# A change to a kernel

A Trainium2 kernel in Tile for eight cores. Each change is traced through the code before it is run; then its result is given, and at the end why.

## The inputs

From the reference program:

~~~python
D_MODEL = 1024
BATCH = 1
SEQ = 256
DEPTH = 4
N_MIXERS = 3
GRID_W = 64
FFN_HIDDEN = -(-8 * D_MODEL // (3 * 256)) * 256
RMS_EPS = 1e-6
LRU_WIDTH = D_MODEL
LRU_HEADS = 8
LRU_BLOCK = LRU_WIDTH // LRU_HEADS
LRU_CONV_W = 4
LRU_C = 8.0
NA_HEADS = 16
NA_HEAD_DIM = D_MODEL // NA_HEADS
NA_WIN_ROWS = 8
NA_WIN_COLS = 16
NEG_INF = -1e30
SC_CONV_W = 3
kernel_name = 'hybrid_lru_natten_shortconv_encoder'
_drawn_inputs = setup_float32
def setup_float32(seed: int = 0) -> dict:
    key = jax.random.key(0)
    ks = jax.random.split(key, 20)
    n_a = (DEPTH + 2) // 3
    n_b = (DEPTH + 1) // 3
    n_c = DEPTH // 3
    f32 = jnp.float32
    def nrm(k, shape, s):
        return jax.random.normal(k, shape, f32) * s
    u = jax.random.uniform(ks[12], (n_a, 2, LRU_WIDTH), f32, 0.9, 0.999)
    p = u ** (1.0 / LRU_C)
    lru_lambda = jnp.log(p) - jnp.log1p(-p)
    return {
        'x': nrm(ks[0], (BATCH, SEQ, D_MODEL), 1.0),
        'c': nrm(ks[1], (BATCH, D_MODEL), 1.0),
        'ada_w': nrm(ks[2], (DEPTH, D_MODEL, 6 * D_MODEL), D_MODEL ** -0.5),
        'ada_b': nrm(ks[3], (DEPTH, 6 * D_MODEL), 0.01),
        'norm_g': 1.0 + nrm(ks[4], (DEPTH, 4, D_MODEL), 0.05),
        'ffn_w_gu': nrm(ks[5], (DEPTH, D_MODEL, 2 * FFN_HIDDEN), D_MODEL ** -0.5),
        'ffn_w_down': nrm(ks[6], (DEPTH, FFN_HIDDEN, D_MODEL), FFN_HIDDEN ** -0.5),
        'lru_w_in': nrm(ks[7], (n_a, D_MODEL, 2 * LRU_WIDTH), D_MODEL ** -0.5),
        'lru_conv_w': nrm(ks[8], (n_a, LRU_CONV_W, LRU_WIDTH), LRU_CONV_W ** -0.5),
        'lru_conv_b': nrm(ks[9], (n_a, LRU_WIDTH), 0.01),
        'lru_gate_w': nrm(ks[10], (n_a, 2, 2, LRU_HEADS, LRU_BLOCK, LRU_BLOCK), LRU_BLOCK ** -0.5),
        'lru_gate_b': nrm(ks[11], (n_a, 2, 2, LRU_WIDTH), 0.01),
        'lru_lambda': lru_lambda,
        'lru_w_out': nrm(ks[13], (n_a, LRU_WIDTH, D_MODEL), LRU_WIDTH ** -0.5),
        'na_w_qkv': nrm(ks[14], (n_b, D_MODEL, 3 * D_MODEL), D_MODEL ** -0.5),
        'na_rpb': nrm(ks[15], (n_b, NA_HEADS, 2 * NA_WIN_ROWS - 1, 2 * NA_WIN_COLS - 1), 0.02),
        'na_w_o': nrm(ks[16], (n_b, D_MODEL, D_MODEL), D_MODEL ** -0.5),
        'sc_w_in': nrm(ks[17], (n_c, D_MODEL, 3 * D_MODEL), D_MODEL ** -0.5),
        'sc_conv_w': nrm(ks[18], (n_c, SC_CONV_W, D_MODEL), SC_CONV_W ** -0.5),
        'sc_w_out': nrm(ks[19], (n_c, D_MODEL, D_MODEL), D_MODEL ** -0.5),
    }
def setup_float32(seed=0):
    import zlib
    import numpy as np
    out = dict(_drawn_inputs(seed))
    spreads = {}
    factors = {'lru_conv_b': 4.549, 'lru_gate_b': 23.604, 'na_rpb': 8.0}
    for name, (base, spread) in spreads.items():
        noise = np.random.default_rng([zlib.crc32(name.encode()), seed]).standard_normal(out[name].shape)
        drawn = base * np.exp(spread * noise) if base else spread * noise
        out[name] = __import__('jax').numpy.asarray(drawn.astype(out[name].dtype))
    for name, factor in factors.items():
        out[name] = (out[name] * factor).astype(out[name].dtype)
    return out
def setup_inputs():
    return {k: jnp.asarray(v).astype(jnp.bfloat16) for k, v in setup_float32(0).items()}
~~~

## The kernel

This version passes the check below. Parts that the changes do not touch are left out, as marked.

~~~python
import concourse.bass as bass
from concourse import mybir
from concourse.masks import make_identity
BF = mybir.dt.bfloat16
F32 = mybir.dt.float32
A = mybir.AluOpType
AF = mybir.ActivationFunctionType
AX = mybir.AxisListType
ALL = ("core_a", "core_b", "hbm")
G8 = [list(range(8))]
D = 1024
T = 256
FH = 2816
FC = FH // 8
FT = (128, 128, 96)
EPS = 1e-6
NEG = -1e30
def input_shard_spec():
    return {
        "ada_w": (None, None, ALL),
        "ffn_w_down": (None, ALL, None),
        "lru_conv_w": (None, None, ALL),
# ... lines 23 to 34 left out
SYNC = mybir.DependencyInfo(mybir.DependencyClass.Sync, mybir.DependencyReason.DATA)
NOSYNC = mybir.DependencyInfo(mybir.DependencyClass.NoSync, mybir.DependencyReason.DATA)
def bcast(ap, n):
    return ap.unsqueeze(1).broadcast_to([ap.shape[0], n, ap.shape[1]])
def kernel(tc, ins, outs):
# ... lines 40 to 42 left out
    with tc.manual_schedule(), tc.sbuf_pool(name="w", bufs=1) as wp, tc.sbuf_pool(name="b", bufs=1) as bp, \
            tc.sbuf_pool(name="t", bufs=1) as tp, \
            tc.psum_pool(name="ps", bufs=1) as pp, tc.tile_pool(name="dr", bufs=1, space=bass.MemoryType.DRAM) as dp:
        def after(inst, dep):
            if dep is not None:
                tc.add_manual_dep(inst.ins, dep.ins.name, SYNC, reason="order")
            return inst
        act = nc.scalar.activation
        table = nc.scalar.preload_act_table_set
        def ps_mm():
            return pp.tile([128, 512], F32, name="psmm", tag="mm", bufs=2)
        def ps_gu():
            return pp.tile([128, 512], F32, name="psgu", tag="gu", bufs=3)
        def ps_st():
            return pp.tile([128, 512], F32, name="psst", tag="st", bufs=2)
# ... lines 58 to 63 left out
        pace = [None]
        def load(dst, src):
            return after(nc.sync.dma_start(dst, src), pace[0])
        def load_ada(i, hs=range(4)):
            if 0 in hs:
                ada[i] = wp.tile([128, 8, 768], BF, name="ada", tag="ada", bufs=2)
            for h in hs:
                load(ada[i][:, 2 * h:2 * h + 2, :],
                     ins["ada_w"][i, 256 * h:256 * h + 256, :].rearrange("(k p) c -> p k c", p=128))
        def load_cols(name, src, ncomp, width, order=None):
            t = wp.tile([128, 8, ncomp, width], BF, name=name)
            for j in order or range(ncomp):
                load(t[:, :, j, :],
                     src[:, bass.ds(pid * width + j * (src.shape[1] // ncomp), width)].rearrange("(k p) c -> p k c", p=128))
            return t
        def load_wout(name, src):
            t = wp.tile([128, 8, 128], BF, name=name)
            load(t[:], src.rearrange("(p k) c -> p k c", k=8))
            return t
        def load_down(i):
            t = wp.tile([128, 3, D], BF, name=f"down{i}")
            load(t[:, 0:2, :], ins["ffn_w_down"][i, 0:256, :].rearrange("(k p) c -> p k c", p=128))
            load(t[0:96, 2, :], ins["ffn_w_down"][i, 256:352, :])
            return t
        def load_gates(j):
            t = wp.tile([128, 4, 128], BF, name=f"gw{j}")
            load(t[:], ins["lru_gate_w"][j].rearrange("d g o k c -> k (d g o) c"))
            return t
        def load_gu(i, cs=range(2)):
            if gu[i] is None:
                gu[i] = wp.tile([128, 8, 2, FC], BF, name=f"gu{i}")
            for c in cs:
                load(gu[i][:, :, c, :], ins["ffn_w_gu"][i][:, bass.ds(pid * FC + c * FH, FC)].rearrange("(k p) c -> p k c", p=128))
        crow = wp.tile([8, 128], BF, name="crow")
# ... lines 98 to 100 left out
        win[0] = wp.tile([128, 8, 2, 128], BF, name="win0")
        def load_win0(c, hs=(0, 1)):
            for h in hs:
                load(win[0][:, 4 * h:4 * h + 4, c, :],
                     ins["lru_w_in"][0][512 * h:512 * h + 512, bass.ds(pid * 128 + c * 1024, 128)].rearrange("(k p) c -> p k c", p=128))
        xrow = tp.tile([128, 2, D], BF, name="xrow", tag="m4a")
        for h in range(2):
            load(xrow[:, h, :], ins["x"][0, h * 128:(h + 1) * 128, :])
        ngr = wp.tile([128, 128], BF, name="ngr")
        nc.sync.dma_start(ngr[:], ins["norm_g"].rearrange("i n (k p) -> (i n k) p", p=128))
        abr = wp.tile([96, 2, 128], BF, name="abr")
        nc.sync.dma_start(abr[:], ins["ada_b"].rearrange("i (t p) -> (i t) p", p=128).rearrange("(h q) p -> q h p", h=2))
        load_win0(1, (0,))
        lamr = wp.tile([4, 128], BF, name="lamr")
        nc.scalar.dma_start(lamr[:], ins["lru_lambda"].rearrange("n d c -> (n d) c"))
        small = wp.tile([13, 128], BF, name="small")
# ... lines 117 to 119 left out
        gbrow = wp.tile([1, 8, 128], BF, name="gbrow")
        nc.scalar.dma_start(gbrow[:], ins["lru_gate_b"].rearrange("n d g c -> (n d g) c").unsqueeze(0))
        ident = wp.tile([128, 128], BF, name="ident")
        make_identity(nc, ident[:])
        identf = wp.tile([128, 128], F32, name="identf")
        make_identity(nc, identf[:])
        ones = wp.tile([128, 512], BF, name="ones")
        nc.vector.memset(ones[:], 1.0)
        eps = wp.tile([128, 1], F32, name="eps")
        nc.vector.memset(eps[:], EPS)
        q25 = wp.tile([128, 1], F32, name="q25")
        nc.vector.memset(q25[:], 0.25)
        od = wp.tile([128, 128], BF, name="od")
        nc.vector.memset(od[:], 1.0 / D)
        e3 = wp.tile([128, 3, 3], BF, name="e3")
        m3t = wp.tile([128, 3, 8, 3], BF, name="m3t")
        nc.vector.memset(e3[:], 0.0)
        nc.vector.memset(m3t[:], 0.0)
        for j in range(3):
            nc.vector.memset(e3[:, j, j:j + 1], 1.0)
            nc.vector.memset(m3t[:, j, :, j], 1.0 / D)
        m3 = wp.tile([24, 3, 128], BF, name="m3")
        cpad = wp.tile([128, T + 4], BF, name="cpad")
        nc.vector.memset(cpad[:], 0.0)
        amask = wp.tile([128, 64], BF, name="amask")
        nc.gpsimd.memset(amask[:], 0.0)
        for half in range(2):
            v = amask[half * 64:half * 64 + 64]
            nc.gpsimd.affine_select(out=v[:, 16:64], in_=v[:, 16:64], compare_op=A.is_ge, fill=NEG,
                                    base=7 - 16, pattern=[[-1, 48]], channel_multiplier=1)
            nc.gpsimd.affine_select(out=v[:, 0:48], in_=v[:, 0:48], compare_op=A.is_ge, fill=NEG,
                                    base=8, pattern=[[1, 48]], channel_multiplier=-1)
        rpad = wp.tile([64, 14, 128], BF, name="rpad")
        nc.gpsimd.memset(rpad[:], 0.0)
        def fill(n, p, dep=None):
            for _ in range(n):
                after(nc.tensor.matmul(p[:, 0:512], ones[:, 0:128], ones[:, 0:512], start=True, stop=True), dep)
        def tr_rows(dst, src, n, eng=None):
            pt = pp.tile([128, 128], BF, name="ptr", tag="gu", bufs=3)
            nc.tensor.transpose(pt[:, 0:n], src, ident[0:n, 0:n])
            if eng:
                act(dst, pt[:, 0:n], AF.Copy)
            else:
                nc.vector.tensor_copy(dst, pt[:, 0:n])
        sm = wp.tile([128, 13], F32, name="sm")
        cact = wp.tile([128, 8], BF, name="cact")
        lam = wp.tile([128, 4], F32, name="lam")
        pfill = ps_mm()
        pcr = pp.tile([128, 128], BF, name="ptr", tag="gu", bufs=3)
# ... lines 169 to 171 left out
        spl = wp.tile([128, 4], F32, name="spl")
        sph = wp.tile([128, 4], F32, name="sph")
        nl = wp.tile([128, 4], F32, name="nl")
        tr_rows(lam[:], lamr[:], 4)
        fill(4, pfill)
        nc.vector.tensor_scalar(out=nl[:], in0=lam[:], scalar1=-1.0, scalar2=None, op0=A.mult)
        nc.vector.tensor_max(spl[:], nl[:], lam[:])
        act(spl[:], spl[:], AF.Exp, scale=-1.0)
        act(spl[:], spl[:], AF.Ln, bias=1.0)
        table("abs_reciprocal_sqrt_and_small")
        nc.vector.tensor_scalar(out=nl[:], in0=nl[:], scalar1=0.0, scalar2=None, op0=A.max)
        nc.vector.tensor_add(spl[:], spl[:], nl[:])
        nc.vector.tensor_scalar(out=sph[:], in0=spl[:], scalar1=-4.0, scalar2=None, op0=A.mult)
        ng = wp.tile([128, 128], F32, name="ng")
        adab = wp.tile([128, 192], F32, name="adab")
        cdiag = wp.tile([128, 11, 128], BF, name="cdiag")
        def small_vectors():
            tr_rows(ng[:], ngr[:], 128, "a")
            for h in range(2):
                tr_rows(adab[:, 96 * h:96 * h + 96], abr[:, h, :], 96, "a")
        def mask_rows():
            pm3 = pp.tile([24, 3, 128], BF, name="pm3", tag="mm", bufs=2)
            for j in range(3):
                nc.tensor.transpose(pm3[:, j, :], m3t[:, j].rearrange("p a b -> p (a b)"), ident[:])
            act(m3[:], pm3[:], AF.Copy)
        def conv_diag(js):
            for j in js:
                col = j if j < 8 else 10 + j - 8
                nc.gpsimd.tensor_scalar(out=cdiag[:, j, :], in0=ident[:], scalar1=sm[:, col:col + 1], scalar2=None, op0=A.mult)
        H = T // 2
        hrecv = [[bp.tile([128, 8, H], BF, name=f"hrecv{i}{h}") for h in range(2)] for i in range(2)]
        mrecv = [bp.tile([128, 8, T], BF, name=f"mrecv{i}") for i in range(2)]
        srecv = [bp.tile([8, T], BF, name=f"srecv{i}") for i in range(2)]
        qrecv = [bp.tile([24, T], BF, name=f"qrecv{i}") for i in range(2)]
        orecv = [bp.tile([128, 8, 128], BF, name=f"orecv{h}") for h in range(2)]
        drecv = [bp.tile([48, 128], F32, name=f"drecv{i}") for i in range(4)]
        xr = bp.tile([128, 8, T], BF, name="xr")
        xo = bp.tile([128, T], F32, name="xo")
        xob = bp.tile([128, T], BF, name="xob")
        q0 = bp.tile([128, T], BF, name="q0")
        nb = wp.tile([128, 2, 2, T], BF, name="nb")
        with tc.collective(replica_groups=G8, sems=56,
                           shared_outs=[*[t[:] for p in hrecv for t in p], *[t[:] for t in mrecv],
                                        *[t[:] for t in srecv], *[t[:] for t in qrecv], *[t[:] for t in orecv],
                                        *[t[:] for t in drecv]]) as cc:
            st = K()
            st.sem = 0
            st.hb = 0
            st.mb = 0
            def xchg(dst, src, **pat):
                s = cc.sems[st.sem]
                st.sem += 1
                inc = cc.remote_dma_broadcast_einops(dst, src, remote_sem=s, **pat)
                trig = cc.last_trigger
                cc.wait_inc(s, inc, acquire=[dst])
                return trig
            def gap(more, behind):
                if more:
                    pace[0] = behind
                    more()
            mods = [None] * 4
            biases = {}
            def mods_a(i, ks=range(8), pm=None):
                if pm is None:
                    pm = ps_st() if i else pp.tile([128, 8], F32, name="pmod", tag="ms", bufs=1)
                for k in ks:
                    for t in range(6):
                        st.mods_mm = nc.tensor.matmul(pm[:, t:t + 1], ada[i][:, k, t * 128:(t + 1) * 128], cact[:, k:k + 1],
                                         start=(k == 0 and t == 0), stop=(k == 7), skip_group_check=True)
                return pm
            def mods_mc(pm):
                mc = tp.tile([128, 6], F32, name="mc")
                act(mc[:], pm[:, 0:6], AF.Copy)
                return mc
            def mods_t(mc):
                pt = pp.tile([6, 128], F32, name="pmt", tag="ms", bufs=1)
                nc.tensor.transpose(pt[:], mc[:], identf[:])
                mt = tp.tile([6, 128], F32, name="mt")
                st.mt = act(mt[:], pt[:], AF.Copy)
                return mt
            def mods_b(i, mc):
                mt = mods_t(mc)
                xchg(drecv[i][:], mt[:], repeat="R t f -> S (R t) f")
            def mods_c_mm(i):
                pc = pp.tile([128, 48], F32, name="pmc", tag="ms", bufs=1)
                nc.tensor.transpose(pc[:], drecv[i][:], identf[0:48, 0:48])
                return pc
            def mods_c(i, pc):
                m = wp.tile([128, 48], F32, name=f"mod{i}")
                nc.vector.tensor_add(m[:], pc[:], adab[:, i * 48:(i + 1) * 48])
                o = K()
                ngv = lambda n: ng[:, (i * 4 + n) * 8:(i * 4 + n) * 8 + 8]
                o.sh = wp.tile([128, 2, 8], BF, name=f"sh{i}")
                o.a = wp.tile([128, 2, 8], F32, name=f"a{i}")
                gp = wp.tile([128, 2, 8], F32, name=f"gp{i}")
                nc.vector.tensor_copy(o.sh[:], m[:].rearrange("p (z s k) -> p z s k", z=2, s=3)[:, :, 0, :])
                for z in range(2):
                    nc.vector.scalar_tensor_tensor(out=o.a[:, z, :], in0=m[:, 24 * z + 8:24 * z + 16], scalar=1.0,
                                                   in1=ngv(2 * z), op0=A.add, op1=A.mult)
                for z in range(2):
                    nc.vector.tensor_mul(gp[:, z, :], m[:, 24 * z + 16:24 * z + 24], ngv(2 * z + 1))
                o.g = wp.tile([128, 2], F32, name=f"g{i}")
                nc.vector.tensor_copy(o.g[:], gp[:, :, bass.ds(pid, 1)].rearrange("p z o -> p (z o)"))
                mods[i] = o
            def fold_bias(i, z, ts=None, pb=None):
                w = gu[i] if z else win[i]
                tiles = [(c, 0, 128) for c in range(w.shape[2])]
                if z:
# ... lines 280 to 282 left out
                if pb is None:
                    pb = pp.tile([128, 8], F32, name="pb", tag="ms", bufs=1)
# ... lines 285 to 292 left out
                b = wp.tile([128, n], F32, name=f"bias{i}{z}")
                biases[i, z] = b
                nf = min(n, 4)
                def copies():
                    act(b[:, 0:nf], pb[:, 0:nf], AF.Copy)
                    if z:
                        act(b[0:96, 4:6], pb[0:96, 4:6], AF.Copy)
                return copies
            def fold_scale(i, z, eng, ks):
                w = gu[i] if z else win[i]
                for k in ks:
                    sc = mods[i].a[:, z, k:k + 1]
                    if eng == "a":
                        act(w[:, k], w[:, k], AF.Copy, scale=sc)
                    else:
                        (nc.gpsimd if eng == "p" else nc.vector).tensor_scalar(out=w[:, k], in0=w[:, k], scalar1=sc,
                                                                               scalar2=None, op0=A.mult)
            def rstd_of(sums, name, dtype=BF):
                r = tp.tile([128, T], dtype, name=name, bufs=2)
                act(r[:], sums, AF.Abs_reciprocal_sqrt, bias=eps[:])
                return r
            def colsum(dst, src, **k):
                nc.tensor.matmul(dst, ones[:, 0:1], src, start=True, stop=True, **k)
            def head(i, z):
                r = K()
                r.P, r.Q = ps_gu(), ps_gu()
                w = gu[i] if z else win[i]
                o = (0, 1) if z or i == 1 else (1, 0) if i == 3 else (1, 2)
                r.main = [(w, o[0], 0), (w, o[1], T)]
                r.last = None
                if not z and i in (1, 2):
                    r.V = ps_gu()
                    r.last = (w, 2 if i == 1 else 0)
                return r
            def half_sum(lhs, recv, f=0, between=None):
                pms = [ps_st(), ps_st()]
                fill(f, pms[0])
                for h in range(2):
                    if h and between:
                        between()
                    for k in range(8):
                        nc.tensor.matmul(pms[h][:, 0:H], lhs(k), recv[h][:, k, :], start=(k == 0), stop=(k == 7))
                return pms
            def in_mm(w, c, lo, sz, dst, ks=range(8)):
                for k in ks:
                    nc.tensor.matmul(dst, w[:, k, c, lo:lo + sz], xr[:, k, :], start=(k == 0), stop=(k == 7))
            def finish(i, z, sums, ni, nz, loads, pre, nxt_table, mid=None, nfill=(0, None), post=None, hook=None):
                b = st.mb
# ... lines 341 to 343 left out
                def p_part(ks):
                    for q in ks:
                        k = q
                        for n, (w, c, lo) in enumerate(r.main):
                            nc.tensor.matmul(r.P[:, lo:lo + T], w[:, k, c, 0:128], xr[:, k, :], start=(q + n == 0), stop=(q == 7),
                                             skip_group_check=True)
                        if r.last:
                            w, c = r.last
                            nc.tensor.matmul(r.V[:, 0:T], w[:, k, c, 0:128], xr[:, k, :], start=(q == 0), stop=(q == 7),
                                             skip_group_check=True)
                p_part(range(pre))
                p2 = ps_mm()
                fill(nfill[0], p2, nfill[1])
                pms = sums(lambda: p_part(range(pre, pre + 1)))
                pre += 1
                if hook:
                    hook()
                mg = tp.tile([128, T], BF, name="mg")
                sqm = tp.tile([128, T], BF, name="sqm")
                p1 = ps_mm()
                s1 = tp.tile([1, T], BF, name="s1")
                for h in range(2):
                    hs = slice(h * H, h * H + H)
                    if h:
                        act(sqm[:, hs], pms[h][:, 0:H], AF.Square)
                    last = nc.vector.tensor_scalar(out=mg[:, hs], in0=pms[h][:, 0:H], scalar1=o.g[:, z:z + 1], scalar2=None, op0=A.mult)
                    if not h:
                        act(sqm[:, hs], pms[h][:, 0:H], AF.Square)
                    if h:
                        colsum(p1[0:1, 0:T], sqm[:])
                        act(s1[:], p1[0:1, 0:T], AF.Copy)
                        xchg(srecv[b][:], s1[:], repeat="R p f -> S (R p) f")
                    xchg(mrecv[b][:, :, hs], mg[:, hs], repeat="R p f -> S p R f")
                gap(loads[1], last)
                sqg = tp.tile([128, T], BF, name="sqg")
                mx = tp.tile([128, T], BF, name="mx")
                act(sqg[:], mg[:], AF.Square)
                nc.vector.scalar_tensor_tensor(out=mx[:], in0=mg[:], scalar=2.0, in1=xob[:], op0=A.mult, op1=A.mult)
                p_part(range(pre, 8))
                if post:
                    post()
                def q_part(h, ks, ns=(0, 1)):
                    hs = slice(h * H, h * H + H)
                    for n in ns:
                        w, c, lo = r.main[n]
                        for k in ks:
                            nc.tensor.matmul(r.Q[:, lo + h * H:lo + h * H + H], w[:, k, c, 0:128], mrecv[b][:, k, hs],
                                             start=(h + n + k == 0), stop=(k == 7), skip_group_check=True)
                nc.tensor.matmul(p2[0:3, 0:T], e3[:, 0, :], q0[:], start=True, stop=False)
                nc.tensor.matmul(p2[0:3, 0:T], e3[:, 1, :], mx[:], start=False, stop=False)
                nc.tensor.matmul(p2[0:3, 0:T], e3[:, 2, :], sqg[:], start=False, stop=True)
                s3 = tp.tile([3, T], BF, name="s3")
                nc.vector.tensor_copy(s3[:], p2[0:3, 0:T])
                xchg(qrecv[b][:], s3[:], repeat="R p f -> S (R p) f")
                r.Pc = tp.tile([128, 2, T], BF, name="Pc", tag="m2c")
                act(r.Pc[:].rearrange("p a t -> p (a t)"), r.P[:], AF.Copy)
                q_part(0, range(4))
                pr = ps_mm()
                pace[0] = nc.tensor.matmul(pr[:, 0:T], od[0:8, :], srecv[b][:], start=True, stop=True)
                r.rm = rstd_of(pr[:, 0:T], "rm", BF)
                loads[2]()
                q_part(0, range(4, 8))
                if mid:
                    mid()
                if nz or ni < 3:
                    q_part(1, range(8))
                else:
                    q_part(1, range(8), (0,))
                    r.q_rest = lambda: q_part(1, range(8), (1,))
                r.t = tp.tile([128, 8, T], BF, name="t")
                def last_q():
                    w, c = r.last
                    for k in range(8):
                        nc.tensor.matmul(r.V[:, T:2 * T], w[:, k, c, 0:128], mrecv[b][:, k, :], start=False, stop=(k == 7),
                                         skip_group_check=True)
                def stats_v(e=nc.vector):
                    r.v = tp.tile([24, 2, T], BF, name="v")
                    e.tensor_mul(r.v[:, 0, :], qrecv[b][:], r.rm[0:24, :])
                    e.tensor_mul(r.v[:, 1, :], r.v[:, 0, :], r.rm[0:24, :])
                def stats_mm():
                    r.prx = ps_mm()
                    nc.tensor.matmul(r.prx[:, 0:T], m3[:, 0, :], qrecv[b][:], start=True, stop=False)
                    for j in range(2):
                        nc.tensor.matmul(r.prx[:, 0:T], m3[:, j + 1, :], r.v[:, j, :], start=False, stop=(j == 1))
                def stats_rx():
                    r.rx = rstd_of(r.prx[:, 0:T], "rx")
                    if nxt_table:
                        table(nxt_table)
                def x_new(qs, e=nc.vector):
                    kss = [slice(2 * q, 2 * q + 2) for q in qs]
                    for n in range(len(kss) + 1):
                        if n < len(kss):
                            ks = kss[n]
                            e.tensor_mul(r.t[:, ks, :], mrecv[b][:, ks, :], bcast(r.rm[:], 2))
                        if n:
                            ks = kss[n - 1]
                            e.tensor_add(xr[:, ks, :], xr[:, ks, :], r.t[:, ks, :])
                def own(part):
                    if part == 0:
                        r.to = tp.tile([128, T], BF, name="to")
                        nc.gpsimd.tensor_mul(r.to[:], mg[:], r.rm[:])
                        nc.gpsimd.tensor_add(xo[:], xo[:], r.to[:])
                    else:
                        nc.gpsimd.tensor_copy(xob[:], xo[:])
                        nc.gpsimd.tensor_mul(q0[:], xo[:], xo[:])
                r.z = tp.tile([128, 2, T], BF, name="z", tag="m2b")
                def comb(cs, hs=slice(0, T), parts=(0, 1)):
                    n = cs.stop - cs.start
                    Q = r.Q[:].rearrange("p (a t) -> p a t", a=2)[:, cs, hs]
                    if 0 in parts:
                        nc.vector.tensor_mul(r.z[:, cs, hs], Q, bcast(r.rm[:, hs], n))
                    if 1 in parts:
                        nc.vector.tensor_add(r.z[:, cs, hs], r.z[:, cs, hs], r.Pc[:, cs, hs])
                def comb_last(dst):
                    return [lambda: nc.vector.tensor_mul(dst, r.V[:, T:2 * T], r.rm[:]),
                            lambda: nc.vector.tensor_add(dst, dst, r.V[:, 0:T]),
                            lambda: nc.vector.tensor_mul(dst, dst, r.rx[:])]
                r.last_q, r.stats_v, r.stats_mm, r.stats_rx, r.x_new, r.own, r.comb, r.comb_last = \
                    last_q, stats_v, stats_mm, stats_rx, x_new, own, comb, comb_last
                return r
            def out_proj(i, hid, nxt, pre, late, nfill=(0, None), post=None, hook=None):
                b = st.hb
                st.hb ^= 1
                for h in range(2):
                    last = hid(h)
                    xchg(hrecv[b][h][:], st.hid[:, h * H:h * H + H], repeat="R (a b) f -> S (R a) b f", sizes={"b": 8})
                gap(nxt[0], last)
                if i != 2:
                    table("abs_reciprocal_sqrt_and_small")
                late()
                return finish(i, 0, lambda f: half_sum(lambda k: wout[i][:, k, :], hrecv[b], 0, f), i, 1, nxt, pre, "silu_and_others", nfill=nfill, post=post, hook=hook)
            def lru(i, j, r, nxt):
                first = i == 0
                bias = biases[i, 0]
                xb = tp.tile([128, T], BF, name="xb", tag="xb")
                ybf = tp.tile([128, T], BF, name="ybf", tag="xb")
                if first:
                    nc.vector.tensor_mul(xb[:], r.px[:, 0:256], r.rx[:])
                else:
                    r.stats_v()
                    r.comb(slice(0, 1))
# ... lines 485 to 487 left out
                    nc.vector.tensor_mul(xb[:], r.z[:, 0, :], r.rx[:])
                nc.vector.tensor_scalar(out=cpad[:, 2:2 + T], in0=xb[:], scalar1=bias[:, 1:2], scalar2=None, op0=A.add)
                pgs = [ps_mm() for _ in range(2)]
                pc = ps_st()
                for g in range(2):
                    for d in range(2):
                        nc.tensor.matmul(pgs[g][:, d * T:(d + 1) * T], gbrow[:, j * 4 + d * 2 + g, :], ones[0:1, 0:T],
                                         start=(d == 0), stop=False, skip_group_check=True)
                if first:
                    fill(1, pc)
# ... lines 498 to 502 left out
                y = tp.tile([128, T], F32, name="y", tag="y")
                if not first:
                    r.comb(slice(1, 2))
                xc = tp.tile([128, T], BF, name="xc")
                nc.vector.tensor_scalar(out=xc[:], in0=pc[:, 0:T], scalar1=sm[:, 8 + j:9 + j], scalar2=None, op0=A.add)
                if not first:
                    nc.vector.tensor_mul(ybf[:], r.z[:, 1, :], r.rx[:])
                    nc.vector.tensor_scalar(out=y[:], in0=ybf[:], scalar1=bias[:, 0:1], scalar2=None, op0=A.add)
                    pb = fold_bias(i, 1, range(3))
                th = tp.tile([128, 2, 2, T], F32, name="th", tag="m4a")
                for g in range(2):
                    for d in range(2):
                        nc.tensor.matmul(pgs[g][:, d * T:(d + 1) * T], gw[j][:, d * 2 + g, :], xc[:], start=False, stop=True,
                                         skip_group_check=True)
                if first:
                    r.py_mm(range(4, 8))
                    nc.vector.tensor_mul(ybf[:], r.py[:, 0:256], r.rx[:])
                    nc.vector.tensor_scalar(out=y[:], in0=ybf[:], scalar1=bias[:, 0:1], scalar2=None, op0=A.add)
                u = tp.tile([128, T], F32, name="yu")
                ue = nc.vector if first else nc.gpsimd
                ue.tensor_mul(u[:], y[:], y[:])
                ue.tensor_scalar(out=u[:], in0=u[:], scalar1=0.044715, scalar2=1.0, op0=A.mult, op1=A.add)
                ue.tensor_mul(u[:], u[:], y[:])
                av = tp.tile([128, 2, T], F32, name="av", tag="m2b")
                a2 = tp.tile([128, 2, T], F32, name="a2", tag="m2a")
                bv = tp.tile([128, 2, T], F32, name="bv", tag="m2c")
                def decay(d):
                    sl = slice(j * 2 + d, j * 2 + d + 1)
                    return act(av[:, d, :], th[:, 0, d, :], AF.Exp, scale=sph[:, sl], bias=sph[:, sl])
                def gated(d):
                    nc.vector.scalar_tensor_tensor(out=bv[:, d, :], in0=th[:, 1, d, :], scalar=1.0, in1=xc[:],
                                                   op0=A.add, op1=A.mult)
                def one_minus(d):
                    nc.vector.scalar_tensor_tensor(out=a2[:, d, :], in0=av[:, d, :], scalar=1.0 - 2.0 ** -24, in1=av[:, d, :],
                                                   op0=A.min, op1=A.mult)
                    return act(a2[:, d, :], a2[:, d, :], AF.Sqrt, scale=-0.25, bias=q25[:])
                for g in range(2):
                    act(th[:, g].rearrange("p d t -> p (d t)"), pgs[g][:], AF.Tanh, scale=0.5)
# ... lines 541 to 543 left out
                gy = tp.tile([128, T], F32, name="gy", tag="m1a")
                def gate():
                    nc.gpsimd.tensor_scalar(out=u[:], in0=u[:], scalar1=0.5, scalar2=0.5, op0=A.mult, op1=A.add)
                    nc.gpsimd.tensor_mul(gy[:], u[:], y[:])
                if first:
# ... lines 549 to 552 left out
                hf = tp.tile([128, T], F32, name="hf")
                hb = tp.tile([128, T], F32, name="hb", tag="m1b")
# ... lines 555 to 584 left out
                st.hid = tp.tile([128, T], BF, name="hid")
                def hid(h):
                    hs = slice(h * H, h * H + H)
                    nc.vector.tensor_add(hf[:, hs], hf[:, hs], hb[:, hs])
                    return nc.vector.tensor_mul(st.hid[:, hs], hf[:, hs], gy[:, hs])
                def late():
                    if first:
                        fold_scale(0, 1, "v", (6, 7))
                        attn_bias_loads()
                    else:
                        r.own(0)
                        r.own(1)
                        fold_scale(i, 1, "v", (2, 3, 6, 7))
                return out_proj(i, hid, nxt, 4 if first else 2, late, (3, None) if first else (5, scan), (lambda: mods_b(1, mc)) if first else None)
            def attn_bias_loads():
                nc.vector.tensor_copy(rpad[:, :, 48:79], st.rpb[:].rearrange("p h y x -> p (h y) x"))
            def attn_bias_pad():
                st.scr = dp.tile([64, 1792], BF, name="scr")
                load(st.scr[:], rpad[:].rearrange("p a b -> p (a b)"))
            def attn_bias_loads_2():
                base = st.scr[:]
                for qr in range(4):
                    for h in range(2):
                        src = bass.AP(base.tensor, base.offset + (3 - qr) * 128 + 63 + h * 896,
                                      [[1791, 64], [128, 4], [1, 64]])
                        load(nb[(qr % 2) * 64:(qr % 2) * 64 + 64, h, qr // 2, :].rearrange("p (r c) -> p r c", r=4), src)
            def attn_bias_mm():
                st.pscs = [ps_st() for _ in range(2)]
                for h in range(2):
                    nc.tensor.matmul(st.pscs[h][:], ident[:], nb[:, h].rearrange("p t k -> p (t k)"), start=True, stop=False,
                                     skip_group_check=True)
            def natten(i, r, nxt):
                bias = biases[i, 0]
                qk = tp.tile([128, 2, T], BF, name="qk", tag="m2a")
# ... lines 619 to 626 left out
                nc.vector.tensor_mul(qk[:, 0, :], r.z[:, 0, :], r.rx[:])
                nc.vector.tensor_scalar(out=qk[:, 0, :], in0=qk[:, 0, :], scalar1=bias[:, 0:1], scalar2=0.125, op0=A.add, op1=A.mult)
                nc.vector.tensor_mul(qk[:, 1, :], r.z[:, 1, :], r.rx[:])
                vv = tp.tile([128, T], BF, name="vv", tag="m1a")
                vt = tp.tile([128, 2, 128], BF, name="vt", tag="m1b")
                P = [[tp.tile([128, T], BF, name="P", tag="sg" if h * t else "fhid", bufs=2 if h * t else 3) for t in range(2)]
                     for h in range(2)]
                dgt = tp.tile([128, 2, 2, 128], BF, name="dg", tag="y")
                dg = [[dgt[:, h, t, :] for t in range(2)] for h in range(2)]
                mx = [[tp.tile([128, 1], F32, name=f"mxs{h}{t}") for t in range(2)] for h in range(2)]
                sm_ = [[tp.tile([128, 1], F32, name=f"smx{h}{t}") for t in range(2)] for h in range(2)]
                for h in range(2):
                    hs = slice(h * 64, h * 64 + 64)
                    for t in range(2):
                        nc.tensor.matmul(pscs[h][:, t * T:(t + 1) * T], qk[hs, 0, t * 128:(t + 1) * 128], qk[hs, 1, :],
                                         start=False, stop=True, skip_group_check=True)
                fb = fold_bias(i, 1)
                zv = r.comb_last(vv[:])
                for t in range(2):
                    for h in range(2):
                        nc.vector.tensor_reduce(out=mx[h][t][:], in_=pscs[h][:, t * T:(t + 1) * T], op=A.max,
                                                axis=AX.X, negate=True)
                        e = act(P[h][t][:], pscs[h][:, t * T:(t + 1) * T], AF.Exp, bias=mx[h][t][:], accum_out=sm_[h][t][:])
                        if h + t:
                            zv[2 * t + h - 1]()
                fb()
                def diag(h):
                    for t in range(2):
                        nc.vector.reciprocal(sm_[h][t][:], sm_[h][t][:])
                    for t in range(2):
                        nc.vector.tensor_scalar(out=dg[h][t], in0=ident[:], scalar1=sm_[h][t][:], scalar2=None, op0=A.mult)
                ppt = [ps_mm() for _ in range(2)]
                PT = tp.tile([128, 2, 2, T], BF, name="PT", tag="m2b")
                def transposes(h):
                    for t in range(2):
                        for kt in range(2):
                            nc.tensor.matmul(ppt[kt][:, h * T + t * 128:h * T + (t + 1) * 128], P[h][t][:, kt * 128:(kt + 1) * 128],
                                             dg[h][t], start=(t + h == 0), stop=True, skip_group_check=True)
                nc.vector.memset(cpad[:, T + 1:T + 4], 0.0)
                pvt = pp.tile([128, 2, 128], BF, name="pvt", tag="gu", bufs=3)
# ... lines 667 to 669 left out
                transposes(0)
                act(vt[:], pvt[:], AF.Copy)
                diag(1)
                po = ps_gu()
                for h in range(2):
                    act(PT[:, h, 0, :], ppt[0][:, h * T:h * T + T], AF.Copy)
                    nc.vector.tensor_copy(PT[:, h, 1, :], ppt[1][:, h * T:h * T + T])
                    if h == 0:
                        pm = mods_a(i + 1, range(4), pp.tile([128, 8], F32, name="pmod", tag="ms", bufs=1))
                        transposes(1)
                    fold_scale(i, 1, "v", () if h == 0 else (0, 1))
                    for kt in range(2):
                        nc.tensor.matmul(po[h * 64:h * 64 + 64, 0:T], vt[:, kt, h * 64:h * 64 + 64], PT[:, h, kt, :],
                                         start=(kt == 0), stop=(kt == 1))
                st.hid = tp.tile([128, T], BF, name="hid")
                def hid(h):
                    hs = slice(h * H, h * H + H)
                    return nc.vector.tensor_scalar(out=st.hid[:, hs], in0=po[:, hs], scalar1=bias[:, 2:3], scalar2=None, op0=A.add)
                def late():
                    r.own(0)
                    r.own(1)
                    fold_scale(i, 1, "v", (2, 3, 4, 5))
                    fold_scale(i, 1, "a", (6, 7))
                    r.x_new((3,))
                    nc.vector.memset(cpad[:, T + 1:T + 4], 0.0)
                return out_proj(i, hid, nxt, 2, late, (2, None), lambda: mods_b(i + 1, mods_mc(pm)), lambda: mods_a(i + 1, range(4, 8), pm))
            def shortconv(i, r, nxt):
                bias = biases[i, 0]
                r.stats_v()
                r.stats_mm()
# ... lines 700 to 703 left out
                ch = tp.tile([128, 2, T], BF, name="ch", tag="m2a")
                nc.vector.tensor_mul(ch[:], r.z[:], bcast(r.rx[:], 2))
                nc.vector.tensor_scalar(out=ch[:, 0, :], in0=ch[:, 0, :], scalar1=bias[:, 1:2], scalar2=None, op0=A.add)
                nc.vector.scalar_tensor_tensor(out=cpad[:, 1:1 + T], in0=ch[:, 1, :], scalar=bias[:, 2:3], in1=ch[:, 0, :],
                                               op0=A.add, op1=A.mult)
                bg = tp.tile([128, T], BF, name="bg", tag="m1a")
                pz = ps_mm()
                fold_bias(i, 1)()
                for q in range(3):
                    nc.tensor.matmul(pz[:, 0:T], cdiag[:, 8 + q, :], cpad[:, q:q + T], start=(q == 0), stop=(q == 2))
                pm = mods_a(i + 1)
                fold_scale(i, 1, "a", range(3))
                for f in r.comb_last(bg[:]):
                    f()
                nc.vector.tensor_scalar(out=bg[:], in0=bg[:], scalar1=bias[:, 0:1], scalar2=None, op0=A.add)
                st.hid = tp.tile([128, T], BF, name="hid")
                def hid(h):
                    hs = slice(h * H, h * H + H)
                    return nc.vector.tensor_mul(st.hid[:, hs], pz[:, hs], bg[:, hs])
                def late():
                    r.own(0)
                    r.own(1)
                    fold_scale(i, 1, "v", range(3, 8))
                    st.mc = mods_mc(pm)
                    r.x_new(range(2, 4))
                    nc.vector.memset(cpad[:, 0:2], 0.0)
                return out_proj(i, hid, nxt, 2, late, (1, None), lambda: mods_b(i + 1, st.mc))
            def ffn(i, r, nxt):
                bias = biases[i, 1]
                hids = []
                pd = [ps_mm(), ps_mm(), ps_st(), ps_st()]
                def down_mm(c, j, lo, n):
                    sz = FT[j]
                    nc.tensor.matmul(pd[c // 2][:, (c % 2) * T + lo:(c % 2) * T + lo + n],
                                     down[i][0:sz, j, c * 128:(c + 1) * 128], hids[j][0:sz, lo:lo + n],
                                     start=(j == 0 and c % 2 == 0), stop=(j == 2), skip_group_check=True)
                def project(j, p, ks):
                    sz = FT[j]
                    for k in ks:
                        for c in range(2):
                            nc.tensor.matmul(p[0:sz, c * T:c * T + T], gu[i][:, k, c, 128 * j:128 * j + sz], xr[:, k, :],
                                             start=(k + c == 0), stop=(k == 7), skip_group_check=True)
                sgs = []
                def silu(j, gr):
                    sz = FT[j]
                    sg = tp.tile([128, T], BF, name="sg", tag="sg", bufs=2)
                    sgs.append(sg)
                    act(sg[0:sz], gr[0:sz, 0, :], AF.Silu, bias=bias[0:sz, 2 * j:2 * j + 1])
                def glu(j, gr):
                    sz, sg = FT[j], sgs[j]
                    hd = tp.tile([128, T], BF, name="fhid", tag="fhid", bufs=3)
                    nc.vector.scalar_tensor_tensor(out=hd[0:sz], in0=gr[0:sz, 1, :], scalar=bias[0:sz, 2 * j + 1:2 * j + 2],
                                                   in1=sg[0:sz], op0=A.add, op1=A.mult)
                    hids.append(hd)
                r.stats_v(nc.gpsimd)
# ... lines 759 to 772 left out
                def scaled(j):
                    sz = FT[j]
                    grs[j] = tp.tile([128, 2, T], BF, name="gr", tag="gr", bufs=2)
                    src = r.z[:] if j == 0 else p[j][0:sz, :].rearrange("p (a t) -> p a t", a=2)
                    nc.vector.tensor_mul(grs[j][0:sz], src, bcast(r.rx[0:sz], 2))
                    silu(j, grs[j])
# ... lines 779 to 791 left out
                snd = tp.tile([128, 2, 8, H], BF, name="snd", tag="m4a")
                for h in range(2):
                    for c in range(8):
                        down_mm(c, 2, h * H, H)
                    for q in range(4):
                        src = pd[q][:].rearrange("p (c t) -> p c t", c=2)[:, :, h * H:h * H + H]
                        if q % 2:
                            last = act(snd[:, h, 2 * q:2 * q + 2, :], src, AF.Copy)
                        else:
                            nc.vector.tensor_copy(snd[:, h, 2 * q:2 * q + 2, :], src)
                    xchg(hrecv[b][h][:], snd[:, h], rearrange="R p S f -> S p R f")
# ... lines 803 to 805 left out
                if i < 3:
                    gap(nxt[0], last)
                    fb()
                    fold_scale(i + 1, 0, "v", range(7))
# ... lines 810 to 818 left out
                sqm = tp.tile([128, T], BF, name="sqm")
                mg = tp.tile([128, T], BF, name="mg")
# ... lines 821 to 826 left out
                s1 = tp.tile([1, T], BF, name="s1")
# ... lines 828 to 833 left out
                xs = tp.tile([128, T], BF, name="xs")
                ot = tp.tile([128, 2, 128], BF, name="ot")
                for h in range(2):
# ... lines 837 to 839 left out
                    pt = pp.tile([128, 128], BF, name="pot", tag="gu", bufs=3)
# ... lines 841 to 855 left out
            st.rpb = wp.tile([64, 2, 7, 31], BF, name="rpb_b")
            load(st.rpb[:], ins["na_rpb"][0, :, 4:11, :].partition_broadcast(64))
            win[1] = wp.tile([128, 8, 3, 128], BF, name="win1")
            def load_win1(cs):
                for c in cs:
                    load(win[1][:, :, c, :], ins["na_w_qkv"][0][:, bass.ds(pid * 128 + c * 1024, 128)].rearrange("(k p) c -> p k c", p=128))
            load_win1((0,))
            sqs = []
            for q in range(4):
                px = pp.tile([128, 2, T], BF, name="px", tag="mm" if q == 3 else "gu", bufs=2 if q == 3 else 3)
# ... lines 866 to 870 left out
                sq = tp.tile([128, 2, T], BF, name="xsq", tag=("gr", "m2a")[q // 2], bufs=2 - q // 2) if q < 3 else \
                    tp.tile([128, 2, T], BF, name="xsq", tag="m2b")
# ... lines 873 to 889 left out
            bias0 = wp.tile([128, 2], F32, name="bias00")
            biases[0, 0] = bias0
            w = win[0]
            pb = pp.tile([128, 8], F32, name="pb", tag="ms", bufs=1)
# ... lines 894 to 905 left out
            def py_scale():
                for k in range(4):
                    nc.vector.tensor_scalar(out=w[:, k, 0, :], in0=w[:, k, 0, :], scalar1=o.a[:, 0, k:k + 1], scalar2=None, op0=A.mult)
# ... lines 909 to 914 left out
            def load_win2(cs):
                for c in cs:
                    load(win[2][:, :, c, :], ins["sc_w_in"][0][:, bass.ds(pid * 128 + c * 1024, 128)].rearrange("(k p) c -> p k c", p=128))
            def loads_f0():
                attn_bias_pad()
                down[0] = load_down(0)
                load_win1((2,))
                attn_bias_loads_2()
                load_gu(1, (0,))
            def loads_m1():
                load_gu(1, (1,))
                load_ada(2, (3,))
                wout[1] = load_wout("wout1", ins["na_w_o"][0])
                win[2] = wp.tile([128, 8, 3, 128], BF, name="win2")
                load_win2((1, 2))
            def loads_f1():
                down[1] = load_down(1)
                load_gu(2)
                wout[2] = load_wout("wout2", ins["sc_w_out"][0])
            def loads_m2():
                load_ada(3, (3,))
                win[3] = wp.tile([128, 8, 2, 128], BF, name="win3")
                load_win3(1)
                load_win3(0)
            def load_win3(c):
                load(win[3][:, :, c, :], ins["lru_w_in"][1][:, bass.ds(pid * 128 + c * 1024, 128)].rearrange("(k p) c -> p k c", p=128))
            def loads_f2():
                down[2] = load_down(2)
                load_gu(3)
                gw[1] = load_gates(1)
                wout[3] = load_wout("wout3", ins["lru_w_out"][1])
            def loads_m3():
                down[3] = load_down(3)
            def loads_f3():
                pass
            def part(i, q):
                return lambda: load_ada(i, (q,))
# ... lines 952 to 960 left out
~~~

## The check

Each version is built for the chip and then run in the instruction-level simulator with its race detector on. The run must end, and the outputs must be finite and agree with the reference within bounds. A version can fail by a data race, a semaphore race, a deadlock, NaN or inf, wrong values, a read of memory that it has not written, or a refusal by the build. The simulator fills memory that was never written with NaN and refuses most reads of bytes that still belong to an earlier tile. Tile gives a tile its slot at its first write; tiles of one tag take their slots in the order in which the code first writes them, while other ready work may be reordered; a deadlock over slots is found when the kernel is built.

## Change 1, to the kernel above

~~~diff
--- before.py
+++ after.py
@@ -137,8 +137,8 @@
         nc.vector.memset(m3t[:], 0.0)
         for j in range(3):
             nc.vector.memset(e3[:, j, j:j + 1], 1.0)
-            nc.vector.memset(m3t[:, j, :, j], 1.0 / D)
-        m3 = wp.tile([24, 3, 128], BF, name="m3")
+            nc.vector.memset(m3t[:, j, :, j], 1.0)
+        msk = wp.tile([24, 3], F32, name="msk")
         cpad = wp.tile([128, T + 4], BF, name="cpad")
         nc.vector.memset(cpad[:], 0.0)
         amask = wp.tile([128, 64], BF, name="amask")
@@ -193,7 +193,7 @@
             pm3 = pp.tile([24, 3, 128], BF, name="pm3", tag="mm", bufs=2)
             for j in range(3):
                 nc.tensor.transpose(pm3[:, j, :], m3t[:, j].rearrange("p a b -> p (a b)"), ident[:])
-            act(m3[:], pm3[:], AF.Copy)
+            act(msk[:], pm3[:, :, 0], AF.Copy)
         def conv_diag(js):
             for j in js:
                 col = j if j < 8 else 10 + j - 8
@@ -397,6 +397,9 @@
                 xchg(qrecv[b][:], s3[:], repeat="R p f -> S (R p) f")
                 r.Pc = tp.tile([128, 2, T], BF, name="Pc", tag="m2c")
                 act(r.Pc[:].rearrange("p a t -> p (a t)"), r.P[:], AF.Copy)
+                if r.last:
+                    r.Vc = tp.tile([128, T], BF, name="Vc")
+                    act(r.Vc[:], r.V[:, 0:T], AF.Copy)
                 q_part(0, range(4))
                 pr = ps_mm()
                 pace[0] = nc.tensor.matmul(pr[:, 0:T], od[0:8, :], srecv[b][:], start=True, stop=True)
@@ -417,14 +420,14 @@
                         nc.tensor.matmul(r.V[:, T:2 * T], w[:, k, c, 0:128], mrecv[b][:, k, :], start=False, stop=(k == 7),
                                          skip_group_check=True)
                 def stats_v(e=nc.vector):
-                    r.v = tp.tile([24, 2, T], BF, name="v")
-                    e.tensor_mul(r.v[:, 0, :], qrecv[b][:], r.rm[0:24, :])
-                    e.tensor_mul(r.v[:, 1, :], r.v[:, 0, :], r.rm[0:24, :])
+                    r.v = tp.tile([24, T], BF, name="v")
+                    rc = tp.tile([24, T], BF, name="rc")
+                    e.tensor_scalar(out=rc[:], in0=r.rm[0:24, :], scalar1=msk[:, 2:3], scalar2=msk[:, 1:2], op0=A.mult, op1=A.add)
+                    e.tensor_mul(rc[:], rc[:], r.rm[0:24, :])
+                    e.scalar_tensor_tensor(out=r.v[:], in0=rc[:], scalar=msk[:, 0:1], in1=qrecv[b][:], op0=A.add, op1=A.mult)
                 def stats_mm():
                     r.prx = ps_mm()
-                    nc.tensor.matmul(r.prx[:, 0:T], m3[:, 0, :], qrecv[b][:], start=True, stop=False)
-                    for j in range(2):
-                        nc.tensor.matmul(r.prx[:, 0:T], m3[:, j + 1, :], r.v[:, j, :], start=False, stop=(j == 1))
+                    nc.tensor.matmul(r.prx[:, 0:T], od[0:24, :], r.v[:], start=True, stop=True)
                 def stats_rx():
                     r.rx = rstd_of(r.prx[:, 0:T], "rx")
                     if nxt_table:
@@ -456,7 +459,7 @@
                         nc.vector.tensor_add(r.z[:, cs, hs], r.z[:, cs, hs], r.Pc[:, cs, hs])
                 def comb_last(dst):
                     return [lambda: nc.vector.tensor_mul(dst, r.V[:, T:2 * T], r.rm[:]),
-                            lambda: nc.vector.tensor_add(dst, dst, r.V[:, 0:T]),
+                            lambda: nc.vector.tensor_add(dst, dst, r.Vc[:]),
                             lambda: nc.vector.tensor_mul(dst, dst, r.rx[:])]
                 r.last_q, r.stats_v, r.stats_mm, r.stats_rx, r.x_new, r.own, r.comb, r.comb_last = \
                     last_q, stats_v, stats_mm, stats_rx, x_new, own, comb, comb_last
@@ -715,11 +718,11 @@
                 fold_scale(i, 1, "a", range(3))
                 for f in r.comb_last(bg[:]):
                     f()
-                nc.vector.tensor_scalar(out=bg[:], in0=bg[:], scalar1=bias[:, 0:1], scalar2=None, op0=A.add)
                 st.hid = tp.tile([128, T], BF, name="hid")
                 def hid(h):
                     hs = slice(h * H, h * H + H)
-                    return nc.vector.tensor_mul(st.hid[:, hs], pz[:, hs], bg[:, hs])
+                    return nc.vector.scalar_tensor_tensor(out=st.hid[:, hs], in0=bg[:, hs], scalar=bias[:, 0:1], in1=pz[:, hs],
+                                                          op0=A.add, op1=A.mult)
                 def late():
                     r.own(0)
                     r.own(1)
~~~

### Trace

1. The hunks, in order.
   - H1: `m3t[:, j, :, j]` is set to 1.0 instead of 1/D. `m3` [24,3,128] BF goes and `msk` [24,3] F32 arrives.
   - H2: `mask_rows` copies `pm3[:, :, 0]` into `msk`.
   - H3: in `finish`, when `r.last` is set, ACT copies `r.V[:, 0:T]` (PSUM, tag "gu") to a new tile `Vc` [128,T] BF.
   - H4: `stats_v` makes `v` [24,T] through a new tile `rc` [24,T]. `stats_mm` becomes one matmul with `od[0:24, :]`.
   - H5: `comb_last` adds `r.Vc` instead of `r.V[:, 0:T]`.
   - H6: shortconv's bias add on `bg` moves into `hid` as a `scalar_tensor_tensor`.

2. H1 and H2, the mask contents. `m3t` is [128,3,8,3], zeroed, and then `m3t[:, j, :, j]` is 1.0. For j=0 the view "p (a b)" has 24 columns, with ones at 0, 3, ..., 21. For j=1 they are at 1, 4, ..., 22, and for j=2 at 2, 5, ..., 23. Transposing gives `pm3[row, j, :]` = 1 where row % 3 == j, the same in all 128 columns, so column 0 suffices and `msk[row, j]` = (row % 3 == j). The value 1.0 is exact in bf16.

3. Is the strided PSUM read legal? `pm3[:, :, 0]` reads three bf16 elements at byte offsets 0, 256 and 512 of each partition. The Trainium skill's PSUM page lets ScalarE read any dtype at a multiple of its element size, and these are. The transposes write 128 unit-step columns at even starts, so each pair is an aligned word. Output shape [24,3] equals input shape [24,3]. This closes.

4. Do the rows of `qrecv` match the mask? The sender is `xchg(qrecv[b][:], s3[:], repeat="R p f -> S (R p) f")` with `s3` [3,T], so row = 3R + p. `s3` rows come from `e3`: row 0 is q0, row 1 is mx, row 2 is sqg. Row 3 is core 1's q0 and gets `msk[3,:]` = (1,0,0). Row 23 is core 7's sqg and gets (0,0,1). The order agrees.

5. H4, the arithmetic. The old sum was (1/D)(Σq0 + rm·Σmx + rm²·Σsqg). The new chain is `rc = rm*msk2 + msk1`, then `rc *= rm`, then `v = (rc + msk0) * qrecv`.
   - Row 0: rc = 0, then 0, and v = 1·q.
   - Row 1: rc = 1, then rm, and v = rm·q.
   - Row 2: rc = rm, then rm², and v = rm²·q.

   `od` is filled with `1.0 / D`, so `od[0:24, :]` against `v` sums 24 rows times 1/1024, which is exact in bf16. The output is the same 128 × T. There is one bf16 rounding of rm² and one of the product, much as the old `v[:, 1]` had two. The values agree.

6. Operand legality in `stats_v`. The two pointer scalars `msk[:, 2:3]` and `msk[:, 1:2]` are both F32, which the Trainium skill's VectorE page requires to match. All operands start at partition 0 in SBUF, so no quadrant differs. In ffn the engine is `nc.gpsimd`, and no operand is in PSUM. Does GpSimd take a `scalar_tensor_tensor`? The printed lines use GpSimd for `tensor_mul`, `tensor_copy` and pointer-scalar `tensor_scalar` (`conv_diag`), but show no `scalar_tensor_tensor` there. The Trainium skill does not say whether that form runs on GpSimd, so nothing printed refuses it and nothing confirms it. It remains a residual risk under H.

7. Order inside `stats_v`. `rc` is written, rewritten in place, and read; Tile records these dependencies and makes the waits. On GpSimd each core handles its own 16 partitions: rows 0-15 on core 0, 16-23 on core 1, and every read stays on the row its own core wrote. `stats_mm` reads all 24 rows of `v`, all written. Reuse of `rc` and `v`, one slot each, waits for the earlier accessors: the last reader of `rc` is the third instruction, and that of `v` is the matmul. Neither depends on anything after the next `stats_v`.

8. Is `msk` written before its first read? The first reader moves from `stats_mm` to `stats_v`. The writer is `mask_rows`, whose call lies in left-out lines, so its place cannot be quoted. The definition stands with the setup helpers, and the first printed `stats_v` is in ffn of layer 0, after a whole lru mixer. Nothing printed puts the call between `stats_v` and `stats_mm`; a little uncertainty remains.

9. Does anything printed still name `m3`? Its former users were `act(m3[:], ...)` and the two matmul lines of `stats_mm`; all are changed.

10. H3, is `r.V[:, 0:T]` complete when copied? `p_part(range(pre))`, `p_part(range(pre, pre + 1))` and `p_part(range(pre, 8))` issue q = 0..7 once each. The V matmul starts at q=0 and stops at q=7, all before the ACT copy in code. The copy waits for them through the tile dependency. `r.last` is set to None in `head` otherwise, so the branch is defined.

11. Could the copy collide with `last_q`? That writes `r.V[:, T:2 * T]` in the same bank, with `start=False`. It is called after `finish` returns, so it follows the copy in trace order and Tile's bank tracking makes it wait for ACT. ACT waits only for matmuls already issued, so no cycle forms. `q_part(0, ...)` meanwhile writes `r.Q`, another bank. The has_written bits of columns T:2T are untouched by an ACT read, so accumulation is as before.

12. H5. `comb_last` first reads V's second half times rm, then adds `Vc`, written for the same r. Both addends are now SBUF, starting at partition 0. The cost is one bf16 rounding, the same kind `Pc` already takes. `Vc` has one slot: layer 1's is last read in natten, before the layer 1 ffn's `finish` writes the next. V's final reader is now the multiply, earlier than before, so the "gu" rotation does not lengthen.

13. H6. `(bg + bias) * pz` equals the old product, with one rounding fewer. Only `pz` is in PSUM, within the one-PSUM-input limit; the scalar is F32 [128,1] in SBUF. `bg` is complete after the `comb_last` loop. Its slot "m1a" was already held until `hid`, and `st.hid` is written by halves, each covering its own columns before its xchg.

14. Space: removed are `m3` at 768 B and half of `v` at 512 B; added are `Vc` 512 B, `rc` 512 B and `msk` 12 B plus padding. The net falls.

15. Weighing. No certain fault was reached. The riskiest new access is the `msk` read in `stats_v`, whose algebra closes through `repeat="R p f -> S (R p) f"` and the diagonal memset; the GpSimd `scalar_tensor_tensor` is the main remaining doubt. The forecast is a pass, with a build refusal as the next likeliest result.

Verdict before the run: it passes the check (chance of passing: 81 in 100).

### Result

The version was refused by the build.

~~~text
ValueError: I-779: Engine Pool is invalid for TensorScalarPtr instruction. Must be DVE. A scalar_tensor_tensor runs only on the Vector engine (DVE), and the compiler refuses the program. Use nc.vector.scalar_tensor_tensor
~~~

## Trying a fix

Step 6 left this open: whether GpSimd takes a `scalar_tensor_tensor`. The message settles it: I-779 names Pool and `TensorScalarPtr`, and `stats_v(nc.gpsimd)` in `ffn` makes `e` that engine for the changed last line. The repair needs the add and the product in forms Pool accepts, such as `tensor_scalar` and `tensor_mul`.

~~~diff
--- before.py
+++ after.py
@@ -425,5 +425,6 @@
                     e.tensor_scalar(out=rc[:], in0=r.rm[0:24, :], scalar1=msk[:, 2:3], scalar2=msk[:, 1:2], op0=A.mult, op1=A.add)
                     e.tensor_mul(rc[:], rc[:], r.rm[0:24, :])
-                    e.scalar_tensor_tensor(out=r.v[:], in0=rc[:], scalar=msk[:, 0:1], in1=qrecv[b][:], op0=A.add, op1=A.mult)
+                    e.tensor_scalar(out=rc[:], in0=rc[:], scalar1=msk[:, 0:1], scalar2=None, op0=A.add)
+                    e.tensor_mul(r.v[:], rc[:], qrecv[b][:])
                 def stats_mm():
                     r.prx = ps_mm()
~~~

The kernel already builds a Pool `tensor_scalar` with a pointer scalar in `conv_diag` and a Pool `tensor_mul` in `own`. On every row one addend of `rc + msk0` is zero, so the extra bf16 store is exact, and no tile is added. Rows stay on their cores. What remains is the Pool `tensor_scalar` with two pointer scalars, the unprinted call of `mask_rows`, and any fault the build had not reached; a pass is likely. Chance of passing: 86 in 100.

The patched version passed the check.

The run bears out the cause: with the fused line gone, the build accepts every engine that `stats_v` gets, the Pool `tensor_scalar` with two pointer scalars included, and the check passes; the patched version was not run on a chip. The patch cures the fault for the check. It gives up the fused form in `lru` and `shortconv` too, where Vector could keep it. No other printed place needs mending.

## Why change 1 failed

The rule that decides the case comes from the message: a `scalar_tensor_tensor` runs on the Vector engine alone. The calls `r.stats_v()` in `lru` and `shortconv` take that engine by default and are legal. Before the change the computing lines of `stats_v` were two `e.tensor_mul`, a form that either engine takes, so passing `nc.gpsimd` was harmless.

On a chip. The build refuses this version, so no program exists and nothing reaches a chip.

The trace in hindsight. Step 6 met the exact place and wrote "nothing printed refuses it and nothing confirms it". Step 15 kept that as the main remaining doubt and still forecast a pass.

The printed code leaned the other way. Every `scalar_tensor_tensor` printed in the kernel before the change is written `nc.vector.`, in `mods_c`, `finish`, `gated`, `one_minus`, `glu` and `shortconv`, while the printed Pool lines use `tensor_mul`, `tensor_add`, `tensor_copy`, `tensor_scalar`, `memset` and `affine_select`. That pattern is a hint, not proof.

The mask and row arithmetic of steps 2, 4 and 5 holds, and the patched version relies on it.

To carry over. When a helper takes its engine as a parameter and gains a new instruction form, list every caller's engine and check that form on each; `scalar_tensor_tensor` is Vector-only by the build's message.
